# A change to a kernel

A Trainium2 kernel in Tile. Each change is traced through the code before it is run; then its result is given, and at the end why.

## The inputs

From the reference program:

~~~python
D_MODEL = 2048
BATCH = 1
SEQ = 512
DEPTH = 1
D_MIX = D_MODEL
D_RNN = D_MIX // 2
RNN_BLOCKS = 16
RNN_BLOCK = D_RNN // RNN_BLOCKS
CONV_WIDTH = 4
LRU_C = 8.0
MLA_HEADS = 8
QK_NOPE = 128
QK_ROPE = 64
V_HEAD = 128
D_ATT = MLA_HEADS * V_HEAD
Q_LORA = 512
KV_LORA = 512
ROPE_THETA = 10000.0
Q_BLOCK = 128
EPS = 1e-6
IN_SPLITS = (D_RNN, D_RNN, Q_LORA, KV_LORA, QK_ROPE, D_ATT)
D_IN = D_RNN + D_RNN + Q_LORA + KV_LORA + QK_ROPE + D_ATT
ADA_SCALE = 0.5
kernel_name = "hymba_rglru_mla_adaln_layer"
_drawn_inputs = setup_inputs
def setup_inputs(seed: int = 0) -> dict:
    key = jax.random.key(seed)
    ks = jax.random.split(key, 24)
    f32 = jnp.float32
    nrm = lambda k, shape, s: jax.random.normal(k, shape, f32) * s
    gain = lambda k, n: 1.0 + 0.02 * jax.random.normal(k, (DEPTH, n), f32)
    x = jax.random.normal(ks[0], (BATCH, SEQ, D_MODEL), f32)
    c = jax.random.normal(ks[1], (BATCH, D_MODEL), f32)
    offsets = jax.random.randint(ks[2], (BATCH, 1), 0, 1024, dtype=jnp.int32)
    positions = offsets + jnp.arange(SEQ, dtype=jnp.int32)[None, :]
    u = jax.random.uniform(ks[3], (DEPTH, D_RNN), f32, 0.9, 0.999)
    sl = u ** (1.0 / LRU_C)
    lru_lambda = jnp.log(sl) - jnp.log1p(-sl)
    return {
        "x": x,
        "c": c,
        "positions": positions,
        "w_ada": nrm(ks[4], (DEPTH, D_MODEL, 3 * D_MODEL), ADA_SCALE * D_MODEL ** -0.5),
        "b_ada": nrm(ks[5], (DEPTH, 3 * D_MODEL), 0.01),
        "w_in": nrm(ks[6], (DEPTH, D_MODEL, D_IN), D_MODEL ** -0.5),
        "conv_w": nrm(ks[7], (DEPTH, CONV_WIDTH, D_RNN), CONV_WIDTH ** -0.5),
        "conv_b": nrm(ks[8], (DEPTH, D_RNN), 0.01),
        "w_rg_a": nrm(ks[9], (DEPTH, RNN_BLOCKS, RNN_BLOCK, RNN_BLOCK), RNN_BLOCK ** -0.5),
        "b_rg_a": nrm(ks[10], (DEPTH, D_RNN), 0.01),
        "w_rg_x": nrm(ks[11], (DEPTH, RNN_BLOCKS, RNN_BLOCK, RNN_BLOCK), RNN_BLOCK ** -0.5),
        "b_rg_x": nrm(ks[12], (DEPTH, D_RNN), 0.01),
        "lru_lambda": lru_lambda,
        "q_a_norm": gain(ks[13], Q_LORA),
        "w_uq": nrm(ks[14], (DEPTH, Q_LORA, MLA_HEADS * (QK_NOPE + QK_ROPE)), Q_LORA ** -0.5),
        "kv_a_norm": gain(ks[15], KV_LORA),
        "w_ukv": nrm(ks[16], (DEPTH, KV_LORA, MLA_HEADS * (QK_NOPE + V_HEAD)), KV_LORA ** -0.5),
        "q_norm_nope": gain(ks[17], QK_NOPE),
        "q_norm_rope": gain(ks[18], QK_ROPE),
        "k_norm_nope": gain(ks[19], QK_NOPE),
        "k_norm_rope": gain(ks[20], QK_ROPE),
        "w_out": nrm(ks[21], (DEPTH, D_MIX, D_MODEL), D_MIX ** -0.5),
    }
def setup_inputs(seed=0):
    import zlib
    import numpy as np
    out = dict(_drawn_inputs(seed))
    spreads = {}
    factors = {'b_ada': 5.21,
     'conv_b': 8.0,
     'b_rg_a': 200.0,
     'b_rg_x': 64.0,
     'q_a_norm': 8.0,
     'w_uq': 3.6,
     'kv_a_norm': 8.0,
     'q_norm_nope': 8.0,
     'q_norm_rope': 8.0,
     'k_norm_nope': 8.0,
     'k_norm_rope': 8.0}
    for name, (base, spread) in spreads.items():
        noise = np.random.default_rng([zlib.crc32(name.encode()), seed]).standard_normal(out[name].shape)
        drawn = base * np.exp(spread * noise) if base else spread * noise
        out[name] = __import__('jax').numpy.asarray(drawn.astype(out[name].dtype))
    for name, factor in factors.items():
        out[name] = (out[name] * factor).astype(out[name].dtype)
    return out
~~~

## The kernel

This version passes the check below. Parts that the changes do not touch are left out, as marked.

~~~python
import itertools
import math
from contextlib import ExitStack, nullcontext
import numpy as np
import concourse.bass as bass
import concourse.bacc as bacc
import concourse.tile as tile
from concourse import mybir
from concourse.bass_utils import run_bass_kernel_spmd
F32 = mybir.dt.float32
F32R = mybir.dt.float32r
BF16 = mybir.dt.bfloat16
I32 = mybir.dt.int32
AF = mybir.ActivationFunctionType
ALU = mybir.AluOpType
AX = mybir.AxisListType
P = 128
S = 512
D = 2048
NK = D // P
NT = S // P
CHUNKS = ((0, 2), (2, 3), (5, 4), (9, 7))
EPS = 1e-6
MLA_H = 8
WIDE = (3, 2, 2)
NARROW = (3, 3, 3)
NPRE = 1
NPOST = 2
NF = 8
GROUP = (4, 2, 2, 1)
MORDER = tuple(range(8)) + tuple(range(20, 24)) + tuple(range(16, 20)) + tuple(range(8, 16)) + tuple(range(24, 32))
TK = (7, 10, 10, 10, 10)
GSTART = 22
NB0 = 0
NB1 = 1
P0 = 8
XA = 4
SETUP = (1, 2)
NACC = 6
GAHEAD = 5
GRATE = 1.7
BANKS = dict(u=(0, 1), f=(2,), sc=(4, 5), tp=(6,), op=(6,), tq=(7,), oa=(2, 3, 0, 1, 7, 4, 5, 6))
QUOTA = (13, 6, 5, 6, 10)
MAGIC = 12582912.0
C_BADA, C_CW, C_CB, C_BA, C_BX, C_LAM, C_QA, C_KVA, NVEC = 0, 48, 80, 88, 96, 104, 112, 116, 120
R_QN, R_KN, R_QR, R_KR, R_IF, R_ID, R_MK, NROW = 0, 128, 256, 320, 384, 416, 544, 672
TWO_PI = 2.0 * math.pi
def _cut(v, q):
    return round(v / q) * q
P1C = _cut(TWO_PI, 2.0 ** -9)
P2C = _cut(TWO_PI - P1C, 2.0 ** -21)
P3C = TWO_PI - P1C - P2C
def _mod2pi(v):
    return v - round(v / TWO_PI) * TWO_PI
C20, C8 = _mod2pi(2.0 ** 20), _mod2pi(256.0)
C20H, C8H = _cut(C20, 2.0 ** -9), _cut(C8, 2.0 ** -9)
INV_FREQ = np.array([
# ... lines 58 to 66 left out
def body(ctx, nc, tc, a):
    V, G, A, PE, DMA = nc.vector, nc.gpsimd, nc.scalar, nc.tensor, nc.sync
    last_tab = [None]
    def act(out, in_, func, **kw):
        return A.activation(out=out, in_=in_, func=func, **kw)
    def tab(out, in_, func, **kw):
        if last_tab[0] is None:
            i = act(out, in_, func, **kw)
        else:
            with tc.issue_after(last_tab[0]):
                i = act(out, in_, func, **kw)
        last_tab[0] = i.ins if hasattr(i, "ins") else i
        return i
    def stt(out, in0, scalar, in1, op0, op1, **kw):
        return V.scalar_tensor_tensor(out=out, in0=in0, scalar=scalar, in1=in1, op0=op0, op1=op1, **kw)
    mark = [None]
    def behind():
        return tc.issue_after(mark[0]) if mark[0] is not None else nullcontext()
    def ins_of(i):
        return i.ins if hasattr(i, "ins") else i
    def ts(o, i, s1, s2, o0, o1=None):
        if s2 is None:
            return V.tensor_scalar(out=o, in0=i, scalar1=s1, scalar2=None, op0=o0)
        return V.tensor_scalar(out=o, in0=i, scalar1=s1, scalar2=s2, op0=o0, op1=o1)
    def tt(o, x, y, op):
        return V.tensor_tensor(out=o, in0=x, in1=y, op=op)
    def split(hi, lo, src):
        act(hi, src, AF.Copy)
        tt(lo, src, hi.bitcast(F32), ALU.subtract)
    def mm(out, lhsT, rhs, start, stop, **kw):
        PE.matmul(out=out, lhsT=lhsT, rhs=rhs, start=start, stop=stop, **kw)
    def mm3(out, wh, wl, xh, xl, start, stop, **kw):
        mm(out, wh, xh, start, False, **kw)
        mm(out, wh, xl, False, False, **kw)
        mm(out, wl, xh, False, stop, **kw)
    def cols(i):
        return slice(i * P, (i + 1) * P)
    def mm_hi(out, wh, c0, xs, start):
        for i, (xh, xl) in enumerate(xs):
            mm(out, wh[:, cols(c0 + i)], xh, start and i == 0, False)
            mm(out, wh[:, cols(c0 + i)], xl, False, False)
    def mm_lo(out, wl, c0, xs, stop):
        for i, (xh, _) in enumerate(xs):
            mm(out, wl[:, cols(c0 + i)], xh, False, stop and i == len(xs) - 1)
    def mm3s(out, wh, wl, xs, start, stop):
        mm_hi(out, wh, 0, xs, start)
        mm_lo(out, wl, 0, xs, stop)
    def run(gen):
        for _ in gen:
            pass
    ctx.enter_context(tc.manual_schedule(engines={mybir.EngineType.SP}))
    cst = ctx.enter_context(tc.tile_pool(name="cst", bufs=1))
    pj = ctx.enter_context(tc.tile_pool(name="pj", bufs=1))
    big = ctx.enter_context(tc.tile_pool(name="big", bufs=1))
    psp = ctx.enter_context(tc.tile_pool(name="psp", bufs=1, space=bass.MemoryType.PSUM))
    wctx = ExitStack()
    WT = ("wraw", "whi", "wlo")
    wpool = [[wctx.enter_context(tc.tile_pool(name=t, bufs=1)) for t in WT], 2 * S, WIDE]
    p1ctx = ExitStack()
    p1 = p1ctx.enter_context(tc.tile_pool(name="p1", bufs=1))
    cyc = {}
    def banks(**kinds):
        for kind, lst in kinds.items():
            cyc[kind] = itertools.cycle(lst)
    def bank(kind, name):
        return psp.tile([P, S], F32, tag=f"b{next(cyc[kind])}", name=name)
    banks(mm=(0, 1, 2, 3, 4, 5), aux=(6, 7))
    def pjt(n, dt=F32, name=None):
        return pj.tile([P, S], dt, tag=f"pj{n}", name=name or f"pj{n}")
    def bigt(n, name, dt=F32):
        return big.tile([P, 2, S], dt, tag=f"B{n}", name=name)
    raws = itertools.cycle((None, None, None, 16, 17))
    def wtile(tag, name, dt=F32R):
        pools, n, bufs = wpool
        i = WT.index(tag)
        return pools[i].tile([P, n], dt, tag=tag, name=name, bufs=bufs[i])
    def wraw():
        n = next(raws) if wpool[1] > S and extra_raw[0] else None
        return wtile("wraw", "wraw", F32) if n is None else bigt(n, "wraw").rearrange("p k s -> p (k s)")
    extra_raw = [True]
    def wload(src, n):
        raw = wraw()
        DMA.dma_start(out=raw[:, :n], in_=src)
        hi, lo = wtile("whi", "whi"), wtile("wlo", "wlo")
        split(hi[:, :n], lo[:, :n], raw[:, :n])
        return hi, lo
    NB = 18
    vec = cst.tile([P, NVEC], F32, name="vec")
    row = cst.tile([P, NROW], F32, name="row")
    pos_i = p1.tile([P, NT], I32, name="pos_i")
    ident = row[:, R_ID:R_ID + P]
    ident_b = cst.tile([P, P], BF16, name="ident_b")
    mask_b = cst.tile([P, P], BF16, name="mask_b")
    ones = cst.tile([P, P], F32, name="ones")
    mhalf = cst.tile([P, 8], F32, name="mhalf")
    mod = cst.tile([P, 48], F32, name="mod")
    modh = cst.tile([P, 48], F32, name="modh")
    rl = cst.tile([P, 2, 2, NT], F32, name="rl")
    qtab = cst.tile([P, 2, NT, 64], F32, name="qtab")
    ktab = pjt(33, F32, "ktab").rearrange("p (f i c) -> p f i c", f=2, i=NT)
    sp8 = cst.tile([P, 8], F32, name="sp8")
    nsp8 = cst.tile([P, 8], F32, name="nsp8")
    kst_h = cst.tile([P, S], F32R, name="kst_h")
    kst_l = cst.tile([P, S], F32R, name="kst_l")
    crow = bigt(15, "crow")
    crow2 = bigt(14, "crow2")
    for i, t in enumerate((crow, crow2)):
        DMA.dma_start(out=t[0:1], in_=a["c"][:, i * 1024:(i + 1) * 1024])
    V.memset(ones, 1.0)
    G.memset(mhalf, -0.5)
    def rsq(out, ss, scale, n):
        G.tensor_scalar(out=out, in0=ss, scalar1=scale, scalar2=EPS, op0=ALU.mult, op1=ALU.add)
        G.tensor_tensor(out=out, in0=out, in1=mhalf[:, :n], op=ALU.pow)
    cb = p1.tile([P, 4, S], F32, name="cb")
    for q in range(4):
        cb_ps = bank("mm", "cb_ps")
        mm(cb_ps, ones[0:1, :], (crow, crow2)[q // 2][0:1, q % 2], True, True)
        tab(cb[:, q], cb_ps, AF.Silu)
    xt = {}
    xn = [0]
    def xslot(name):
        n = xn[0]
        xn[0] += 1
        return pjt((36, 37, 34, 35)[n % 4], F32, name)
    def xload(k, keep=False):
        xt[k] = pjt(34 + k, F32, f"x{k}") if keep else xslot(f"x{k}")
        DMA.dma_start(out=xt[k], in_=a["x"][k])
    an = [0]
    ttr_last = [None]
    def ttr(t, cv, j, first, last):
        with behind():
            ttr_last[0] = V.tensor_tensor_reduce(
                out=t, in0=t, in1=cv, op0=ALU.mult, op1=ALU.add, scale=1.0,
                scalar=vec[:, C_BADA + j:C_BADA + j + 1] if first else modh[:, j:j + 1],
                accum_out=(mod if last else modh)[:, j:j + 1])
    def ada(j, parts=1):
        t = p1.tile([P, 4, S], F32, tag="ada", name="ada", bufs=3)
        w = 4 // parts
        for n in range(parts):
            c = slice(n * w, (n + 1) * w)
            DMA.dma_start(out=t[:, c], in_=a["ada"][j][:, n * w * S:(n + 1) * w * S].rearrange("p (k s) -> p k s", k=w))
            ttr(t[:, c], cb[:, c], j, n == 0, n == parts - 1)
            yield
    def ada_late(j, cbt, ring):
        for hf in range(2):
            t = bigt(ring[an[0] % len(ring)], "ada")
            an[0] += 1
            DMA.dma_start(out=t, in_=a["ada"][j][:, hf * 1024:(hf + 1) * 1024].rearrange("p (k s) -> p k s", k=2))
            ttr(t, cbt[hf], j, hf == 0, hf == 1)
            yield
    def setup_rope():
        rt = bigt(12, "rt").rearrange("p k s -> p (k s)")
        tmp = lambda nm: rt[:, "abcde".index(nm) * P:("abcde".index(nm) + 1) * P]
        posf = p1.tile([P, NT], F32, tag="posf", name="posf")
        V.tensor_copy(out=posf, in_=pos_i)
        ang, nn, n2, xx, kk = tmp("a"), tmp("b"), tmp("c"), tmp("d"), tmp("e")
        for i in range(NT):
            ts(ang[:, i * 32:(i + 1) * 32], row[:, R_IF:R_IF + 32], posf[:, i:i + 1], None, ALU.mult)
        def rnd(o, i, s):
            ts(o, i, s, MAGIC, ALU.mult, ALU.add)
            ts(o, o, -MAGIC, None, ALU.add)
        def fma(o, i, s, o2):
            stt(o, i, s, o2, ALU.mult, ALU.add)
        rnd(nn, ang, 1.0 / 256.0)
        fma(ang, nn, -256.0, ang)
        rnd(n2, nn, 1.0 / 4096.0)
        fma(nn, n2, -4096.0, nn)
        ts(xx, n2, C20H, None, ALU.mult)
        fma(xx, nn, C8H, xx)
        rnd(kk, xx, 1.0 / TWO_PI)
        for c in (P1C, P2C, P3C):
            fma(xx, kk, -c, xx)
        fma(xx, n2, C20 - C20H, xx)
        fma(xx, nn, C8 - C8H, xx)
        rnd(kk, ang, 1.0 / TWO_PI)
        for c in (P1C, P2C, P3C):
            fma(ang, kk, -c, ang)
        tt(xx, xx, ang, ALU.add)
        rnd(kk, xx, 1.0 / TWO_PI)
        for c in (P1C, P2C, P3C):
            fma(xx, kk, -c, xx)
        ts(xx, xx, 3.1415925, -3.1415925, ALU.min, ALU.max)
        sn, cs = nn, n2
        tab(sn, xx, AF.Sin)
        tab(cs, xx, AF.Sin, scale=0.5)
        tt(cs, cs, cs, ALU.mult)
        ts(cs, cs, -2.0, 1.0, ALU.mult, ALU.add)
        sm = (128 + 64) ** -0.5
        ts(row[:, R_QN:R_QN + P], row[:, R_QN:R_QN + P], sm, None, ALU.mult)
        ts(row[:, R_QR:R_QR + 64], row[:, R_QR:R_QR + 64], sm, None, ALU.mult)
        for t, g0 in ((qtab, R_QR), (ktab, R_KR)):
            for f, sc in enumerate((cs, sn)):
                for hf in range(2):
                    gv = row[:, g0 + 32 * hf:g0 + 32 * hf + 32].rearrange("p (o c) -> p o c", o=1)
                    tt(t[:, f, :, 32 * hf:32 * hf + 32], sc.rearrange("p (i c) -> p i c", i=NT),
                       gv.broadcast_to([P, NT, 32]), ALU.mult)
        V.tensor_copy(out=ident_b, in_=ident)
        V.tensor_copy(out=mask_b, in_=row[:, R_MK:R_MK + P])
    def setup_sp():
        lam = vec[:, C_LAM:C_LAM + 8]
        tmp = lambda nm: p1.tile([P, 8], F32, tag="sp" + nm, name="sp" + nm)
        ab, s, y, y2, acc, rc = (tmp(x) for x in "abcdef")
        act(ab, lam, AF.Abs)
        tab(s, ab, AF.Sigmoid, scale=-1.0)
        ts(rc, s, -1.0, 2.0, ALU.mult, ALU.add)
        V.reciprocal(out=rc, in_=rc)
        tt(y, s, rc, ALU.mult)
        tt(y2, y, y, ALU.mult)
        V.memset(acc, 1.0 / 17.0)
        for kx in range(7, -1, -1):
            tt(acc, acc, y2, ALU.mult)
            ts(acc, acc, 1.0 / (2 * kx + 1), None, ALU.add)
        tt(acc, acc, y, ALU.mult)
        ts(rc, lam, -1.0, 0.0, ALU.mult, ALU.max)
        ts(rc, rc, 8.0, None, ALU.mult)
        stt(sp8, acc, 16.0, rc, ALU.mult, ALU.add)
        ts(nsp8, sp8, -1.0, None, ALU.mult)
    ss8 = p1.tile([P, 8], F32, name="ss8")
    sqj = bigt(13, "sqj").rearrange("p k s -> p (k s)")
    def xsq(i):
        for j in range(2):
            t = bigt(2 + 2 * i + j, "xtok").rearrange("p k s -> p (k s)")
            DMA.dma_start(out=t, in_=a["xtok"][i][:, j * 1024:(j + 1) * 1024])
            act(sqj, t, AF.Square, accum_out=ss8[:, j * 4 + i:j * 4 + i + 1])
            if j == 0:
                for k in range(KT0):
                    PE.transpose(xps[k][:, i * P:(i + 1) * P], t[:, k * P:(k + 1) * P], ident)
    hh, hl = {}, {}
    ada0 = [ada(16, 2), ada(0, 2)]
    KT0 = CHUNKS[0][1]
    DMA.dma_start(out=ident, in_=a["row"][:, R_ID:R_ID + P])
    xps = [bank("aux", "xps") for k in range(KT0)]
    for i in range(NT + 1):
        if i == XA:
            DMA.dma_start(out=vec, in_=a["vec"])
            ts(vec[:, 16:32], vec[:, 16:32], 1.0, None, ALU.add)
            run(ada0[0])
        if i < NT:
            xsq(i)
    for k in range(KT0):
        xt[k] = pjt(34 + k, F32, f"x{k}")
        V.tensor_copy(out=xt[k], in_=xps[k])
    rx = p1.tile([P, NT], F32, name="rx")
    G.tensor_tensor(out=rx, in0=ss8[:, 0:4], in1=ss8[:, 4:8], op=ALU.add)
    rsq(rx, rx, 1.0 / D, NT)
    rb_ps = bank("aux", "rb_ps")
    for i in range(NT):
        mm(rb_ps[:, i * P:(i + 1) * P], rx[:, i:i + 1].broadcast_to([P, P]), ident, True, True)
    rb = p1.tile([P, S], F32, tag="rb", name="rb")
    act(rb, rb_ps, AF.Copy)
    def make_h(k):
        if k >= CHUNKS[0][1]:
            xload(k)
            G.tensor_tensor(out=xt[k], in0=xt[k], in1=rb, op=ALU.mult)
        parts = 2 if k < KT0 else 1
        if k:
            yield from ada(16 + k, parts)
        yield from ada0[1] if k == 0 else ada(k, parts)
        x = xt[k]
        t = bigt(k, f"h{k}", F32R)
        hh[k], hl[k] = t[:, 0], t[:, 1]
        if k < CHUNKS[0][1]:
            stt(x, x, mod[:, 16 + k:17 + k], rb, ALU.mult, ALU.mult)
            ts(hh[k], x, mod[:, k:k + 1], None, ALU.add)
            i = stt(hl[k], x, mod[:, k:k + 1], hh[k].bitcast(F32), ALU.add, ALU.subtract)
            mark[0] = ins_of(i)
        else:
            act(hh[k], x, AF.Identity, scale=mod[:, 16 + k:17 + k], bias=mod[:, k:k + 1])
            act(x, x, AF.Identity, scale=mod[:, 16 + k:17 + k], bias=mod[:, k:k + 1])
            tt(hl[k], x, hh[k].bitcast(F32), ALU.subtract)
    run(make_h(0))
    NG = NF // 4
    wfs = {(k, n): bigt(6 + k * NG + n, "wfs", F32R) for k in range(KT0) for n in range(NG)}
    wfraw = {kn: pjt(16 + i, F32, "wfraw") for i, kn in enumerate(wfs)}
    def wf_load(k, n):
        raw = wfraw[k, n]
        DMA.dma_start(out=raw, in_=a["winf"][k, n])
        act(wfs[k, n][:, 0], raw, AF.Copy)
    def wf_lo(k, n):
        tt(wfs[k, n][:, 1], wfraw[k, n], wfs[k, n][:, 0].bitcast(F32), ALU.subtract)
    for n in range(NG):
        wf_load(0, n)
    los = iter(range(NG))
    for i, _ in enumerate(make_h(1)):
        if i >= NB0:
            with tc.issue_after(ins_of(ttr_last[0])):
                for n in itertools.islice(los, NB1):
                    wf_lo(0, n)
    for n in los:
        with behind():
            wf_lo(0, n)
    for n in range(NG):
        wf_load(1, n)
        with behind():
            wf_lo(1, n)
    DMA.dma_start(out=row[:, :R_ID], in_=a["row"][:, :R_ID])
    DMA.dma_start(out=row[:, R_MK:], in_=a["row"][:, R_MK:])
    DMA.dma_start(out=pos_i, in_=a["pos"])
    XR, GR, QC, KVC, GA, KR = 0, 8, 16, 20, 24, 32
    slot = {m: pjt(m) for m in range(33)}
    NCH = len(CHUNKS)
    def evac(ci, m, ps):
        if ci == 0:
            act(slot[m], ps, AF.Copy)
        else:
            tt(slot[m], ps, slot[m], ALU.add)
    def hs(ci):
        k0, kc = CHUNKS[ci]
        return [(hh[k], hl[k]) for k in range(k0, k0 + kc)]
    def proj_group(ci, g):
        kc, G = CHUNKS[ci][1], GROUP[ci]
        ms = MORDER[g * G:(g + 1) * G]
        wh, wl = wload(a[f"win{ci}"][g], G * kc * P)
        ps = [bank("mm", "pp") for _ in ms]
        for i in range(G):
            mm_hi(ps[i], wh, i * kc, hs(ci), True)
        for i, m in enumerate(ms):
            mm_lo(ps[i], wl, i * kc, hs(ci), True)
            evac(ci, m, ps[i])
    def proj_last(n, kind, parts):
        ps = bank(kind, "pp")
        kc = CHUNKS[LC][1]
        for k0, k1 in parts:
            wh, wl = wload(a[f"win{LC}"][n, :, k0 * P:k1 * P], (k1 - k0) * P)
            mm3s(ps, wh, wl, hs(LC)[k0:k1], k0 == 0, k1 == kc)
            if k1 == kc:
                evac(LC, MORDER[n], ps)
            yield
    def proj_first(ms):
        k0, kc = CHUNKS[0]
        ps = [bank("mm" if n < 6 else "aux", "pp") for n, m in enumerate(ms)]
        for k in range(k0, k0 + kc):
            for i, (w, h) in enumerate(((0, hh), (0, hl), (1, hh))):
                for n, m in enumerate(ms):
                    mm(ps[n], wfs[k, n // 4][:, w, (n % 4) * P:(n % 4 + 1) * P], h[k], k == k0 and i == 0, k == k0 + kc - 1 and i == 2)
        for n, m in enumerate(ms):
            evac(0, m, ps[n])
    def proj_kr(ci):
        k0, kc = CHUNKS[ci]
        ps = bank("mm", "pk")
        raw = wraw()
        DMA.dma_start(out=raw[:, :kc * 64], in_=a[f"wkr{ci}"])
        hl_ = wtile("whi", "wkhl")
        w3 = hl_[:, :kc * P].rearrange("p (k h c) -> p k h c", k=kc, h=2)
        r3 = raw[:, :kc * 64].rearrange("p (k c) -> p k c", k=kc)
        act(w3[:, :, 0], r3, AF.Copy)
        tt(w3[:, :, 1], r3, w3[:, :, 0].bitcast(F32), ALU.subtract)
        for i, (h, l) in enumerate(hs(ci)):
            mm(ps, hl_[:, cols(i)], h, i == 0, False)
            mm(ps, hl_[:, cols(i)], l, False, i == kc - 1)
        evac(ci, KR, ps)
    LC = NCH - 1
    for ci in range(LC):
        nk0, nkc = CHUNKS[ci + 1]
        hgen = itertools.chain.from_iterable(make_h(k) for k in range(nk0, nk0 + nkc))
        done = 0
        ng = 32 // GROUP[ci]
        g0 = NF // GROUP[ci] if ci == 0 else 0
        if ci == 0:
            proj_first(MORDER[:NF])
        for g in range(g0, ng):
            while done < 2 * nkc * (g + 1 - g0) // (ng - 1 - g0):
                next(hgen, None)
                done += 1
            if g == (g0 + ng) // 2:
                proj_kr(ci)
            proj_group(ci, g)
            if ci == SETUP[0] and g == SETUP[1]:
                with behind():
                    setup_rope()
            if ci == SETUP[0] and g == SETUP[1] + 3:
                setup_sp()
        run(hgen)
    p1ctx.close()
    extra_raw[0] = False
    rgctx = ExitStack()
    rg = rgctx.enter_context(tc.tile_pool(name="rg", bufs=1))
    LK0 = CHUNKS[-1][0]
    FREE = list(range(LK0)) + list(range(16, NB))
    kvt = [bigt(FREE[i], f"kvt{i}", F32R) for i in range(5)]
    XC = [FREE[5 + i] for i in range(4)]
    AL = [FREE[9 + i] for i in range(2)]
    xcn, aln = [0], [0]
    def half(tags, cnt, cache, name):
        n = cnt[0]
        cnt[0] += 1
        if n % 2 == 0:
            cache[0] = bigt(tags[(n // 2) % len(tags)], name)
        return cache[0][:, n % 2]
    xcc, alc = [None], [None]
    def tmp(name):
        return rg.tile([P, S], F32, tag="t", name=name, bufs=4)
    def rg_conv(m):
        w = lambda t: vec[:, C_CW + 8 * t + m:C_CW + 8 * t + m + 1]
        x = slot[XR + m]
        xc = half(XC, xcn, xcc, "xc")
        act(xc, x, AF.Identity, scale=w(3), bias=vec[:, C_CB + m:C_CB + m + 1])
        for s in (1, 2, 3):
            stt(xc[:, s:S], x[:, 0:S - s], w(3 - s), xc[:, s:S], ALU.mult, ALU.add)
        xs = rg.tile([P, 2, S], F32R, tag="xs", name="xs", bufs=2)
        xh, xl = xs[:, 0], xs[:, 1]
        split(xh, xl, xc)
        raw = rg.tile([P, 256], F32, tag="graw", name="graw", bufs=2)
        DMA.dma_start(out=raw, in_=a["wrg"][m])
        gh = rg.tile([P, 256], F32R, tag="gh", name="gh", bufs=2)
        gl = rg.tile([P, 256], F32R, tag="gl", name="gl", bufs=2)
# ... lines 473 to 477 left out
        tab(x, pr, AF.Sigmoid, bias=vec[:, C_BA + m:C_BA + m + 1])
        ig = tmp("ig")
        tab(ig, pi, AF.Sigmoid, bias=vec[:, C_BX + m:C_BX + m + 1])
        tt(xc, ig, xc, ALU.mult)
        return xc
    def rg_decay(m):
        r = slot[XR + m]
        al = half(AL, aln, alc, "al")
        tab(al, r, AF.Exp, scale=nsp8[:, m:m + 1])
        tab(r, r, AF.Tanh, scale=sp8[:, m:m + 1])
        a2 = tmp("a2")
        act(a2, al, AF.Square)
        stt(r, a2, 1.0, r, ALU.add, ALU.mult)
        return al
    def rg_scan(m, xc, al):
        r = slot[XR + m]
        tab(r, r, AF.Sqrt)
        tt(xc, r, xc, ALU.mult)
        V.tensor_tensor_scan(out=r, data0=al, data1=xc, initial=0.0, op0=ALU.mult, op1=ALU.add)
    def lat_stat(sq0, j, src):
        if j == 0:
            act(sq0, src, AF.Square)
            return
        sq = tmp("lsq")
        act(sq, src, AF.Square)
        tt(sq0, sq0, sq, ALU.add)
        if j == 3:
            ps = bank("aux", "lps")
            for i in range(NT):
                mm(ps[:, i:i + 1], sq0[:, i * P:(i + 1) * P], ones[:, 0:1], True, True)
            return ps
    def lat_fin(ps, which):
        ss = cst.tile([P, NT], F32, name=f"ls{which}")
        V.tensor_copy(out=ss, in_=ps[:, 0:NT])
        rsq(rl[:, which, 0, :], ss, 1.0 / 512.0, NT)
        tt(rl[:, which, 1, :], rl[:, which, 0, :], rl[:, which, 0, :], ALU.mult)
    def lat_split(hi, lo, src, gcol):
        act(hi, src, AF.Copy, scale=vec[:, gcol:gcol + 1])
        stt(lo, src, vec[:, gcol:gcol + 1], hi.bitcast(F32), ALU.mult, ALU.subtract)
# ... lines 517 to 521 left out
    def latent(m, base, which, hi, lo, gcol, cache=[None]):
        j = m - base
        if j == 0:
            cache[0] = rg.tile([P, S], F32, tag="lacc", name="lacc")
        lps = lat_stat(cache[0], j, slot[m])
        if j:
            hi[j] = pjt(m - 1, F32R, f"lat{m}")
        lat_split(hi[j], lo[j], slot[m], gcol + j)
        if j == 3:
            lat_fin(lps, which)
    def do_kr():
        tp = bank("aux", "krt")
        for i in range(NT):
            PE.transpose(tp[:, i * P:(i + 1) * P], slot[KR][:, i * P:(i + 1) * P], ident)
        t4 = tmp("kr4")
        act(t4, tp, AF.Copy)
        v4 = t4.rearrange("p (i h c) -> p i h c", i=NT, h=2)
        k_ = tmp("k_")
        k3 = k_[:, 0:256].rearrange("p (i c) -> p i c", i=NT)
        tt(k3, v4[:, :, 0], v4[:, :, 1], ALU.add)
        q3 = k_[:, 256:512].rearrange("p (i c) -> p i c", i=NT)
        act(q3, k3, AF.Square)
        sk = cst.tile([P, NT], F32, name="sk")
        V.tensor_reduce(out=sk, in_=q3, axis=AX.X, op=ALU.add)
        rsq(sk, sk, 1.0 / 64.0, NT)
        tt(k3, k3, sk.rearrange("p (i o) -> p i o", o=1).broadcast_to([P, NT, 64]), ALU.mult)
        ab = tmp("kab")
        A_ = ab[:, 0:256].rearrange("p (i c) -> p i c", i=NT)
        B_ = ab[:, 256:512].rearrange("p (i c) -> p i c", i=NT)
        tt(A_, k3, ktab[:, 0], ALU.mult)
        tt(B_, k3, ktab[:, 1], ALU.mult)
        tt(k3[:, :, 0:32], A_[:, :, 0:32], B_[:, :, 32:64], ALU.subtract)
        tt(k3[:, :, 32:64], B_[:, :, 0:32], A_[:, :, 32:64], ALU.add)
        eh = rg.tile([P, NT, 64], F32R, tag="eh", name="eh")
        act(eh, k3, AF.Copy)
        for dst in (kst_h, kst_l):
            tp = bank("aux", "ktp")
            e = tmp("ke").rearrange("p (i d c) -> p i d c", i=NT, d=2)
            for d in range(2):
                if dst is kst_h:
                    V.tensor_copy(out=e[:, :, d], in_=eh.bitcast(F32))
                else:
                    tt(e[:, :, d], k3, eh.bitcast(F32), ALU.subtract)
            for i in range(NT):
                PE.transpose(tp[:, i * P:(i + 1) * P], e[:, i].rearrange("p d c -> p (d c)"), ident)
            act(dst, tp, AF.Copy)
    yh, yl = {}, {}
    def fin_gr(m):
        yt = tmp("yt")
        tt(yt, slot[XR + m], slot[GR + m], ALU.mult)
        yh[m] = pjt(XR + m, F32R, f"yh{m}")
        yl[m] = pjt(GR + m, F32R, f"yl{m}")
        split(yh[m], yl[m], yt)
    banks(mm=(0, 1, 2, 3), aux=(4, 5, 6, 7))
    xcs, als = {}, {}
    for n, m in enumerate(MORDER[:24]):
        run(proj_last(n, "mm", ((0, 7),)))
        if n == 16:
            proj_kr(LC)
            do_kr()
        if n in (19, 23):
            for m in range(n - 19, n - 15):
                tab(slot[GR + m], slot[GR + m], AF.Silu)
            for m in range(n - 19, n - 15):
                fin_gr(m)
        if n in (4, 5):
            for t in (2 * n - 8, 2 * n - 7):
# ... lines 589 to 610 left out
    wpool[:] = [[ctx.enter_context(tc.tile_pool(name=t + "n", bufs=1)) for t in WT], S, NARROW]
    p3ctx = ExitStack()
    p3 = p3ctx.enter_context(tc.tile_pool(name="p3", bufs=1))
    HT = FREE[5:]
    banks(**BANKS)
    KT, QT = HT[0:3], HT[3:6]
    grp = {}
    def produce(g):
# ... lines 619 to 621 left out
        qp = [p3.tile([P, S], F32R, tag=f"qp{(2 * g + d) % 3}", name="qp") for d in range(2)]
# ... lines 623 to 638 left out
        def nope(pb, which, grow, dst):
            kt = [p3.tile([P, S], F32, tag="kt", name="kt", bufs=2) for _ in range(2)]
            s = p3.tile([P, 2, 4], F32, tag="hs", name="hs", bufs=2)
            for u in range(2):
                act(kt[u], pb[u], AF.Copy)
            for u in range(2):
                for q in range(4):
                    jk = p3.tile([P, P], BF16, tag="jk", name="jk")
# ... lines 647 to 668 left out
        def val(pb):
            for i in range(NT):
                for d in range(2):
                    c0 = (i % 2) * 256 + d * P
                    act(vt4[d][:, i], pb[i // 2][:, c0:c0 + P], AF.Copy, scale=rl[:, 0, 0, i:i + 1])
            yield
        def qpe():
# ... lines 676 to 680 left out
            qs = p3.tile([P, S], F32, tag="qa", name="qs")
# ... lines 682 to 686 left out
            o = p3.tile([P, S], F32, tag="qb", name="qo")
            act(o, tp, AF.Square)
            s = p3.tile([P, 8], F32, tag="hs8", name="hs8")
# ... lines 690 to 698 left out
            B_ = p3.tile([P, S], F32, tag="qa", name="qB")
# ... lines 700 to 706 left out
            oh = p3.tile([P, NT, 2, 64], F32R, tag="oh", name="oh", bufs=1)
            act(oh, o4, AF.Copy)
            yield
            for h in range(2):
                e = p3.tile([P, NT, 2, 64], F32, tag="qa", name="qe")
# ... lines 712 to 732 left out
    def attend(g):
        kT, qT, qp, vt4 = grp[g]
        for hd in range(2):
            h = 2 * g + hd
            PT = p3.tile([P, NT, S], F32, tag="PT", name="PT")
            def block(i):
# ... lines 739 to 747 left out
                nm = p3.tile([P, 1], F32, tag="nm", name="nm", bufs=4)
                sm = p3.tile([P, 1], F32, tag="sm", name="sm", bufs=4)
                V.tensor_reduce(out=nm, in_=sp[:, :n], axis=AX.X, op=ALU.max, negate=True)
                pr = p3.tile([P, S], F32, tag="pr", name="pr", bufs=2)
# ... lines 752 to 761 left out
            def pv():
# ... lines 763 to 766 left out
                yt = p3.tile([P, S], F32, tag="yt", name="yt")
# ... lines 768 to 771 left out
                (tab if h == MLA_H - 1 else act)(yh[8 + h], yt, AF.Copy)
                tt(yl[8 + h], yt, yh[8 + h].bitcast(F32), ALU.subtract)
                yield
            for i in range(NT):
                b = block(i)
                next(b)
                pipe.append(b)
                yield
            p = pv()
            next(p)
            pipe.append(p)
            yield
    YS = [QC + 3, KVC + 3, KR, 33, 34, KVC, KVC + 1, KVC + 2]
    ops = {}
    HV = [slice(0, S // 2), slice(S // 2, S)]
    def oproj(m, k0, k1, first, last, kind="oa"):
        halves = m == order[-1]
        if first:
            if halves:
                for i in range(2):
                    ops[m, i] = bank(kind, "oa")
            else:
                ops[m] = bank(kind, "oa")
        wh, wl = wload(a["wout"][m][:, k0 * P:k1 * P], (k1 - k0) * P)
        xs = [(yh[k], yl[k]) for k in range(k0, k1)]
        if halves:
            for i, t in enumerate(HV):
                mm3s(ops[m, i][:, t], wh, wl, [(xh[:, t], xl[:, t]) for xh, xl in xs], first, last)
        else:
            mm3s(ops[m], wh, wl, xs, first, last)
    cb2, acc = [], {}
    AT = list(range(LK0, 16))
    def load_c():
        for i in range(2):
            t = bigt(AT[5 + i], f"cbo{i}")
            DMA.dma_start(out=t, in_=a["c"].broadcast_to([P, D])[:, i * 1024:(i + 1) * 1024]
                          .rearrange("p (k s) -> p k s", k=2))
            cb2.append(t)
    silued, half, half3 = set(), set(), set()
    ring = AT[NACC // 2:5]
    order = list(range(NACC, NACC + 4)) + list(range(NACC)) + list(range(NACC + 4, 16))
    agen = itertools.chain.from_iterable(ada_late(32 + m, cb2, ring) for m in order)
    nada = [0]
    def gates(n):
        while nada[0] < min(32, n):
            next(agen)
            nada[0] += 1
    def paced():
        st = 0
        for n, _ in enumerate(fillers()):
            if cb2 and len(half) >= 0 and n >= GSTART:
                st += 1
                gates(int(st * GRATE))
            yield
    def fillers():
        for n, m in enumerate(MORDER[24:]):
            steps = proj_last(24 + n, "f", ((0, 4), (4, 7)))
            next(steps)
            yield
            next(steps)
            if n == 7:
                for mm_ in MORDER[24:]:
                    tab(slot[mm_], slot[mm_], AF.Silu)
                    silued.add(mm_)
            yield
# ... lines 837 to 872 left out
    def advance():
        for g_ in list(pipe):
            try:
                next(g_)
            except StopIteration:
                pipe.remove(g_)
    fill = paced()
    done = [0]
    def ticks(prod, att, n, quota):
# ... lines 882 to 886 left out
        for s in range(n):
            advance()
            want = -(-7 * (s + 1) // n) if prod is not None else 0
            while pc < want:
                next(prod, None)
                pc += 1
            if att is not None:
                next(att, None)
            while done[0] < f0 + quota * (s + 1) // n:
                next(fill, None)
                done[0] += 1
    ticks(produce(0), None, TK[0], QUOTA[0])
    for g in range(4):
        ticks(produce(g + 1) if g < 3 else None, attend(g), TK[g + 1], QUOTA[g + 1])
    while pipe:
        advance()
        next(fill, None)
    run(fill)
    p3ctx.close()
    gates(32)
    XRT = FREE[0:5] + [HT[i] for i in (0, 1, 3)]
    xo = {}
    def oload(mp):
        xo[mp] = bigt(XRT[mp], "xo")
        for d in range(2):
            DMA.dma_start(out=xo[mp][:, d], in_=a["x"][2 * mp + d])
    def ofin(m, ps):
        r = xo[m // 2][:, m % 2]
        for i, t in enumerate(HV if m == order[-1] else [slice(0, S)]):
            stt(r[:, t], (ps if m != order[-1] else ops[m, i])[:, t], mod[:, 32 + m:33 + m], r[:, t], ALU.mult, ALU.add)
            A.dma_start(out=a["out"][m][:, t], in_=r[:, t])
    for n in range(GAHEAD):
        oload(order[2 * n] // 2)
    for m in order[4 + NPRE:4 + NPRE + NPOST]:
        oproj(m, 8, 12, True, False)
        half.add(m)
    for n, m in enumerate(order):
        ks = [(15, 16)] if m in half3 else [(12, 16)] if m in half else [(8, 12), (12, 16)]
        if m not in acc and m not in half:
            ks = [(0, 4), (4, 8)] + ks
        for k0, k1 in ks:
            oproj(m, k0, k1, k0 == 0 or (m in acc and k0 == 8), k1 == 16)
        if n % 2 == 0 and n // 2 + GAHEAD < 8:
            oload(order[2 * (n // 2 + GAHEAD)] // 2)
        if m in acc:
            tt(acc[m], ops[m], acc[m], ALU.add)
            ofin(m, acc[m])
        else:
            ofin(m, ops.get(m))
def _layout(x, c, positions, w_ada, b_ada, w_in, conv_w, conv_b, w_rg_a, b_rg_a, w_rg_x, b_rg_x, lru_lambda,
            q_a_norm, w_uq, kv_a_norm, w_ukv, q_norm_nope, q_norm_rope, k_norm_nope, k_norm_rope, w_out):
    f = np.float32
    con = np.ascontiguousarray
    d = {}
    d["x"] = con(x[0].T).reshape(NK, P, S)
    d["xtok"] = con(x[0]).reshape(NT, P, D)
    d["c"] = con(c).reshape(1, D)
    d["pos"] = con(positions[0].reshape(NT, P).T)
    d["ada"] = con(w_ada[0].T).reshape(48, P, D)
    w = w_in[0]
    cols = np.concatenate([w[:, 0:2048], w[:, 2048:2560], w[:, 2560:3072], w[:, 3136:4160]], axis=1)
    c4 = cols.reshape(NK, P, 32, P)
    c4 = c4[:, :, list(MORDER)]
    for ci, (k0, kc) in enumerate(CHUNKS):
        G = GROUP[ci]
        t = c4[k0:k0 + kc].reshape(kc, P, 32 // G, G, P)
        d[f"win{ci}"] = con(t.transpose(2, 1, 3, 0, 4)).reshape(32 // G, P, G * kc * P)
    kc = CHUNKS[0][1]
    d["winf"] = con(c4[:kc, :, :NF].reshape(kc, P, NF // 4, 4 * P).transpose(0, 2, 1, 3))
    kr4 = w[:, 3072:3136].reshape(NK, P, 64)
    for ci, (k0, kc) in enumerate(CHUNKS):
        d[f"wkr{ci}"] = con(kr4[k0:k0 + kc].transpose(1, 0, 2)).reshape(P, kc * 64)
    g = np.zeros((8, P, 2, P), f)
    for m in range(8):
        for gi, wr in enumerate((w_rg_a[0], w_rg_x[0])):
            for b in range(2):
                g[m, b * 64:(b + 1) * 64, gi, b * 64:(b + 1) * 64] = wr[2 * m + b]
    d["wrg"] = g.reshape(8, P, 256)
    uk = w_ukv[0].reshape(2, 2, P, 4, 2, 2, P)
    t = uk.transpose(3, 0, 2, 1, 5, 4, 6)
    d["wuk"] = con(t[:, :, :, :, 0].transpose(0, 2, 1, 3, 4, 5)).reshape(4, P, 1024)
    d["wuv"] = con(t[:, :, :, :, 1].transpose(0, 2, 1, 3, 4, 5)).reshape(4, P, 1024)
    uq = w_uq[0].reshape(2, 2, P, 4, 2, 192).transpose(3, 0, 2, 1, 4, 5)
    d["wqn"] = con(uq[..., 0:128].transpose(0, 2, 1, 3, 4, 5)).reshape(4, P, 1024)
    uq2 = w_uq[0].reshape(4, P, 4, 2, 192).transpose(2, 1, 0, 3, 4)
    d["wqp"] = con(uq2[..., 128:192]).reshape(4, P, 512)
    d["wout"] = con(w_out[0].reshape(16, P, 16, P).transpose(2, 1, 0, 3)).reshape(16, P, 2048)
    v = np.zeros((P, NVEC), f)
    v[:, 0:48] = b_ada[0].reshape(48, P).T
    v[:, C_CW:C_CW + 32] = conv_w[0].reshape(4, 8, P).transpose(2, 0, 1).reshape(P, 32)
    for col, arr in ((C_CB, conv_b), (C_BA, b_rg_a), (C_BX, b_rg_x), (C_LAM, lru_lambda)):
        v[:, col:col + 8] = arr[0].reshape(8, P).T
# ... lines 979 to 989 left out
def kernel(**inputs):
    arrays = _layout(**{k: np.asarray(v) for k, v in inputs.items()})
    nc = bacc.Bacc("TRN2", target_bir_lowering=False, num_devices=1, dynamic_dma_scratch_size=1024)
    a = {k: nc.dram_tensor("in_" + k, v.shape, mybir.dt.from_np(v.dtype), kind="ExternalInput").ap()
         for k, v in arrays.items()}
    a["out"] = nc.dram_tensor("out", (16, P, S), F32, kind="ExternalOutput").ap()
    with tile.TileContext(nc, schedule_with_timeline_sim=True) as tc:
        with ExitStack() as ctx:
            body(ctx, nc, tc, a)
    r = run_bass_kernel_spmd(nc, [{"in_" + k: v for k, v in arrays.items()}], core_ids=[0])
    o = np.asarray(r.results[0]["out"]).reshape(D, S)
    return np.ascontiguousarray(o.T).reshape(1, S, D)
~~~

## The check

Each version is built for the chip and then run in the instruction-level simulator with its race detector on. The run must end, and the outputs must be finite and agree with the reference within bounds. A version can fail by a data race, a semaphore race, a deadlock, NaN or inf, wrong values, a read of memory that it has not written, or a refusal by the build. The simulator fills memory that was never written with NaN and refuses most reads of bytes that still belong to an earlier tile. Tile gives a tile its slot at its first write; tiles of one tag take their slots in the order in which the code first writes them, while other ready work may be reordered; a deadlock over slots is found when the kernel is built.

## Change 1, to the kernel above

~~~diff
--- before.py
+++ after.py
@@ -34,8 +34,9 @@
 NB0 = 0
 NB1 = 1
 P0 = 8
-XA = 4
-SETUP = (1, 2)
+XA = (0, 6)
+SQ0 = (0, 5, 10, 15)
+SETUP = (0, 2)
 NACC = 6
 GAHEAD = 5
 GRATE = 1.7
@@ -153,7 +154,7 @@
     NB = 18
     vec = cst.tile([P, NVEC], F32, name="vec")
     row = cst.tile([P, NROW], F32, name="row")
-    pos_i = p1.tile([P, NT], I32, name="pos_i")
+    pos_i = cst.tile([P, NT], I32, name="pos_i")
     ident = row[:, R_ID:R_ID + P]
     ident_b = cst.tile([P, P], BF16, name="ident_b")
     mask_b = cst.tile([P, P], BF16, name="mask_b")
@@ -168,29 +169,31 @@
     nsp8 = cst.tile([P, 8], F32, name="nsp8")
     kst_h = cst.tile([P, S], F32R, name="kst_h")
     kst_l = cst.tile([P, S], F32R, name="kst_l")
-    crow = bigt(15, "crow")
-    crow2 = bigt(14, "crow2")
-    for i, t in enumerate((crow, crow2)):
-        DMA.dma_start(out=t[0:1], in_=a["c"][:, i * 1024:(i + 1) * 1024])
+    c4 = p1.tile([4, S], F32, name="c4")
+    DMA.dma_start(out=c4, in_=a["c"])
+    id4 = p1.tile([4, 4], F32, name="id4")
+    DMA.dma_start(out=id4, in_=a["row"][0:4, R_ID:R_ID + 4])
     V.memset(ones, 1.0)
     G.memset(mhalf, -0.5)
     def rsq(out, ss, scale, n):
         G.tensor_scalar(out=out, in0=ss, scalar1=scale, scalar2=EPS, op0=ALU.mult, op1=ALU.add)
         G.tensor_tensor(out=out, in0=out, in1=mhalf[:, :n], op=ALU.pow)
     cb = p1.tile([P, 4, S], F32, name="cb")
+    ch, cl = (p1.tile([4, S], F32R, name=f"c4{n}") for n in "hl")
+    sel = p1.tile([4, 4, P], F32R, name="sel")
+    V.tensor_copy(out=sel, in_=id4.rearrange("p (q o) -> p q o", o=1).broadcast_to([4, 4, P]))
+    tab(c4, c4, AF.Silu)
+    split(ch, cl, c4)
+    cps = [bank("mm", "cb_ps") for _ in range(4)]
+    for r in (ch, cl):
+        for q in range(4):
+            mm(cps[q], sel[:, q], r, r is ch, r is cl)
     for q in range(4):
-        cb_ps = bank("mm", "cb_ps")
-        mm(cb_ps, ones[0:1, :], (crow, crow2)[q // 2][0:1, q % 2], True, True)
-        tab(cb[:, q], cb_ps, AF.Silu)
+        if q % 2:
+            act(cb[:, q], cps[q], AF.Copy)
+        else:
+            V.tensor_copy(out=cb[:, q], in_=cps[q])
     xt = {}
-    xn = [0]
-    def xslot(name):
-        n = xn[0]
-        xn[0] += 1
-        return pjt((36, 37, 34, 35)[n % 4], F32, name)
-    def xload(k, keep=False):
-        xt[k] = pjt(34 + k, F32, f"x{k}") if keep else xslot(f"x{k}")
-        DMA.dma_start(out=xt[k], in_=a["x"][k])
     an = [0]
     ttr_last = [None]
     def ttr(t, cv, j, first, last):
@@ -215,9 +218,9 @@
             ttr(t, cbt[hf], j, hf == 0, hf == 1)
             yield
     def setup_rope():
-        rt = bigt(12, "rt").rearrange("p k s -> p (k s)")
-        tmp = lambda nm: rt[:, "abcde".index(nm) * P:("abcde".index(nm) + 1) * P]
-        posf = p1.tile([P, NT], F32, tag="posf", name="posf")
+        rt = [pjt(34 + i, F32, f"rt{i}") for i in range(2)]
+        tmp = lambda nm: rt["abcde".index(nm) // 4][:, cols("abcde".index(nm) % 4)]
+        posf = cst.tile([P, NT], F32, name="posf")
         V.tensor_copy(out=posf, in_=pos_i)
         ang, nn, n2, xx, kk = tmp("a"), tmp("b"), tmp("c"), tmp("d"), tmp("e")
         for i in range(NT):
@@ -264,7 +267,7 @@
         V.tensor_copy(out=mask_b, in_=row[:, R_MK:R_MK + P])
     def setup_sp():
         lam = vec[:, C_LAM:C_LAM + 8]
-        tmp = lambda nm: p1.tile([P, 8], F32, tag="sp" + nm, name="sp" + nm)
+        tmp = lambda nm: cst.tile([P, 8], F32, name="sp" + nm)
         ab, s, y, y2, acc, rc = (tmp(x) for x in "abcdef")
         act(ab, lam, AF.Abs)
         tab(s, ab, AF.Sigmoid, scale=-1.0)
@@ -281,43 +284,43 @@
         ts(rc, rc, 8.0, None, ALU.mult)
         stt(sp8, acc, 16.0, rc, ALU.mult, ALU.add)
         ts(nsp8, sp8, -1.0, None, ALU.mult)
-    ss8 = p1.tile([P, 8], F32, name="ss8")
-    sqj = bigt(13, "sqj").rearrange("p k s -> p (k s)")
-    def xsq(i):
-        for j in range(2):
-            t = bigt(2 + 2 * i + j, "xtok").rearrange("p k s -> p (k s)")
-            DMA.dma_start(out=t, in_=a["xtok"][i][:, j * 1024:(j + 1) * 1024])
-            act(sqj, t, AF.Square, accum_out=ss8[:, j * 4 + i:j * 4 + i + 1])
-            if j == 0:
-                for k in range(KT0):
-                    PE.transpose(xps[k][:, i * P:(i + 1) * P], t[:, k * P:(k + 1) * P], ident)
     hh, hl = {}, {}
+    KT0 = CHUNKS[0][1]
     ada0 = [ada(16, 2), ada(0, 2)]
-    KT0 = CHUNKS[0][1]
-    DMA.dma_start(out=ident, in_=a["row"][:, R_ID:R_ID + P])
-    xps = [bank("aux", "xps") for k in range(KT0)]
-    for i in range(NT + 1):
-        if i == XA:
-            DMA.dma_start(out=vec, in_=a["vec"])
-            ts(vec[:, 16:32], vec[:, 16:32], 1.0, None, ALU.add)
+    ss_ps = bank("aux", "ss_ps")
+    def xload(i):
+        if i in (0, 7):
+            for d in range(2):
+                xt[2 * i + d] = pjt((34, 36)[i // 7] + d, F32, f"x{2 * i + d}")
+                DMA.dma_start(out=xt[2 * i + d], in_=a["xp"][i][:, d * S:(d + 1) * S])
+        else:
+            t = bigt(8 + i, "xp")
+            DMA.dma_start(out=t, in_=a["xp"][i].rearrange("p (d s) -> p d s", d=2))
+            xt[2 * i], xt[2 * i + 1] = t[:, 0], t[:, 1]
+    sums = [None]
+    def xsq(k):
+        sq = p1.tile([P, S], F32, tag="sq", name="sq", bufs=4)
+        act(sq, xt[k], AF.Square)
+        if k in SQ0:
+            sums[0] = sq
+        else:
+            tt(sums[0], sums[0], sq, ALU.add)
+        if k + 1 in SQ0 or k == NK - 1:
+            mm(ss_ps, ones, sums[0], k < SQ0[1], k == NK - 1)
+    DMA.dma_start(out=vec, in_=a["vec"])
+    ts(vec[:, 16:32], vec[:, 16:32], 1.0, None, ALU.add)
+    for i in range(NK // 2):
+        if i == XA[0]:
             run(ada0[0])
-        if i < NT:
-            xsq(i)
-    for k in range(KT0):
-        xt[k] = pjt(34 + k, F32, f"x{k}")
-        V.tensor_copy(out=xt[k], in_=xps[k])
-    rx = p1.tile([P, NT], F32, name="rx")
-    G.tensor_tensor(out=rx, in0=ss8[:, 0:4], in1=ss8[:, 4:8], op=ALU.add)
-    rsq(rx, rx, 1.0 / D, NT)
-    rb_ps = bank("aux", "rb_ps")
-    for i in range(NT):
-        mm(rb_ps[:, i * P:(i + 1) * P], rx[:, i:i + 1].broadcast_to([P, P]), ident, True, True)
+        if i == XA[1]:
+            next(ada0[1])
+        xload(i)
+        for d in range(2):
+            xsq(2 * i + d)
     rb = p1.tile([P, S], F32, tag="rb", name="rb")
-    act(rb, rb_ps, AF.Copy)
+    ts(rb, ss_ps, 1.0 / D, EPS, ALU.mult, ALU.add)
+    ts(rb, rb, -0.5, None, ALU.pow)
     def make_h(k):
-        if k >= CHUNKS[0][1]:
-            xload(k)
-            G.tensor_tensor(out=xt[k], in0=xt[k], in1=rb, op=ALU.mult)
         parts = 2 if k < KT0 else 1
         if k:
             yield from ada(16 + k, parts)
@@ -325,18 +328,17 @@
         x = xt[k]
         t = bigt(k, f"h{k}", F32R)
         hh[k], hl[k] = t[:, 0], t[:, 1]
-        if k < CHUNKS[0][1]:
-            stt(x, x, mod[:, 16 + k:17 + k], rb, ALU.mult, ALU.mult)
+        stt(x, x, mod[:, 16 + k:17 + k], rb, ALU.mult, ALU.mult)
+        if k < KT0:
             ts(hh[k], x, mod[:, k:k + 1], None, ALU.add)
-            i = stt(hl[k], x, mod[:, k:k + 1], hh[k].bitcast(F32), ALU.add, ALU.subtract)
+        else:
+            act(hh[k], x, AF.Identity, bias=mod[:, k:k + 1])
+        i = stt(hl[k], x, mod[:, k:k + 1], hh[k].bitcast(F32), ALU.add, ALU.subtract)
+        if k < KT0:
             mark[0] = ins_of(i)
-        else:
-            act(hh[k], x, AF.Identity, scale=mod[:, 16 + k:17 + k], bias=mod[:, k:k + 1])
-            act(x, x, AF.Identity, scale=mod[:, 16 + k:17 + k], bias=mod[:, k:k + 1])
-            tt(hl[k], x, hh[k].bitcast(F32), ALU.subtract)
     run(make_h(0))
     NG = NF // 4
-    wfs = {(k, n): bigt(6 + k * NG + n, "wfs", F32R) for k in range(KT0) for n in range(NG)}
+    wfs = {(k, n): bigt(4 + k * NG + n, "wfs", F32R) for k in range(KT0) for n in range(NG)}
     wfraw = {kn: pjt(16 + i, F32, "wfraw") for i, kn in enumerate(wfs)}
     def wf_load(k, n):
         raw = wfraw[k, n]
@@ -431,11 +433,6 @@
             if g == (g0 + ng) // 2:
                 proj_kr(ci)
             proj_group(ci, g)
-            if ci == SETUP[0] and g == SETUP[1]:
-                with behind():
-                    setup_rope()
-            if ci == SETUP[0] and g == SETUP[1] + 3:
-                setup_sp()
         run(hgen)
     p1ctx.close()
     extra_raw[0] = False
@@ -576,6 +573,10 @@
     xcs, als = {}, {}
     for n, m in enumerate(MORDER[:24]):
         run(proj_last(n, "mm", ((0, 7),)))
+        if n == SETUP[0]:
+            setup_rope()
+        if n == SETUP[1]:
+            setup_sp()
         if n == 16:
             proj_kr(LC)
             do_kr()
@@ -804,8 +805,7 @@
     def load_c():
         for i in range(2):
             t = bigt(AT[5 + i], f"cbo{i}")
-            DMA.dma_start(out=t, in_=a["c"].broadcast_to([P, D])[:, i * 1024:(i + 1) * 1024]
-                          .rearrange("p (k s) -> p k s", k=2))
+            DMA.dma_start(out=t, in_=a["c"][2 * i:2 * i + 2].rearrange("(o k) s -> o k s", o=1).broadcast_to([P, 2, S]))
             cb2.append(t)
     silued, half, half3 = set(), set(), set()
     ring = AT[NACC // 2:5]
@@ -908,8 +908,7 @@
     xo = {}
     def oload(mp):
         xo[mp] = bigt(XRT[mp], "xo")
-        for d in range(2):
-            DMA.dma_start(out=xo[mp][:, d], in_=a["x"][2 * mp + d])
+        DMA.dma_start(out=xo[mp], in_=a["xp"][mp].rearrange("p (d s) -> p d s", d=2))
     def ofin(m, ps):
         r = xo[m // 2][:, m % 2]
         for i, t in enumerate(HV if m == order[-1] else [slice(0, S)]):
@@ -938,9 +937,8 @@
     f = np.float32
     con = np.ascontiguousarray
     d = {}
-    d["x"] = con(x[0].T).reshape(NK, P, S)
-    d["xtok"] = con(x[0]).reshape(NT, P, D)
-    d["c"] = con(c).reshape(1, D)
+    d["xp"] = con(x[0].T.reshape(8, 2, P, S).transpose(0, 2, 1, 3)).reshape(8, P, 2 * S)
+    d["c"] = con(c).reshape(4, S)
     d["pos"] = con(positions[0].reshape(NT, P).T)
     d["ada"] = con(w_ada[0].T).reshape(48, P, D)
     w = w_in[0]
~~~

### Trace

1. The diff in order.
   - Constants: `XA = (0, 6)`, new `SQ0`, `SETUP = (0, 2)`.
   - `pos_i` moves from `p1` to `cst`.
   - `crow`/`crow2` (tags B15, B14) give way to `c4`, `id4`, `ch`, `cl`, `sel` in `p1`. The broadcast of c becomes eight matmuls into banks 0 to 3.
   - `xslot` and the old `xload` go.
   - `setup_rope` temporaries move to pj34 and pj35, with `posf` in `cst`.
   - `setup_sp` temporaries move to `cst`.
   - The `xtok`/transpose block goes, with the load of `ident`. New are `ss_ps` (b6), an `xload` into pj34 to pj37 and B9 to B14, and `sq` with `bufs=4`.
   - `rb` is computed on the Vector engine.
   - `make_h` loses its load and shares one `stt`.
   - `wfs` moves from B6..B9 to B4..B7.
   - The setups move into the last projection loop.
   - `load_c`, `oload` and `_layout` follow the new `c` and `xp`.

2. Broadcast of c. `a["c"]` is (4, 512) and `c4` is [4, S], so the shapes agree. `sel[p, q, :]` is the 4x4 identity spread over 128 columns. `mm(cps[q], sel[:, q], r, r is ch, r is cl)` contracts over 4 partitions and gives row q on all 128 partitions. Each of the four groups sits in its own bank, starting with `ch` and ending with `cl`, so no start flag clears another group's bits. Engines are legal: the PSUM readers are ScalarE and VectorE.

3. Sum of squares. With `SQ0 = (0, 5, 10, 15)`, k=0 makes `sums`, k=1..4 add to it, and k=4 issues the matmul with start true (4 < 5). Matmuls follow at k=9 and k=14 without start, and k=15 is its own sum and stops. Could `sq` deadlock, as `sums` pins one of four slots? Four added tiles pass through the other three slots. Each is read once by its `tt` and then free, and slots come from a free pool, so k=4 can take the slot of k=1. Closed by `tt(sums[0], sums[0], sq, ALU.add)`.

4. New x slots. i=0 gives x0, x1 in pj34, pj35; i=7 gives x14, x15 in pj36, pj37. i=1..6 give B9..B14 holding x2..x13. Later `bigt(k, f"h{k}")` reuses them: h9 takes B9 after `make_h(2)` and `make_h(3)` have read x2 and x3. h12 takes B12 after x8 and x9 are used. h14 takes B14 after x12 and x13. In every case the old readers come earlier in program order, so no cycle forms.

5. `wfs` in B4..B7. They are read in `proj_first`, traced before `hgen` steps into `make_h(2..4)`; h4 on B4 comes after. h5..h7 come in the next chunk. `rt` in pj34 and pj35 follows the last reads of x0 and x1. `"abcde".index("e")` is 4, giving `rt[1]` at `cols(0)`, in bounds.

6. Who writes `ident` now? It is `row[:, 416:544]`. The line `DMA.dma_start(out=ident, in_=a["row"][:, R_ID:R_ID + P])` is removed. The remaining loads are `row[:, :R_ID]` (0 to 416) and `row[:, R_MK:]` (544 on). `id4` is a separate 4x4 tile. So no printed line writes columns 416 to 544. `V.tensor_copy(out=ident_b, in_=ident)` and the transposes in `do_kr` still read them. This is a read of unwritten memory, if the kernel builds and runs.

7. Space, as `p1` grows visibly, per partition in bytes. The pools `cst`, `pj`, `big`, W and `p1` are open together; `rg` opens only after `p1ctx.close()`.
   - pj: tags 0..37, 38 x 2048 = 77824.
   - big: tags 0..17, 18 x 4096 = 73728.
   - W: `WIDE = (3, 2, 2)` tiles of 1024 words, 7 x 4096 = 28672.
   - cst before: vec 480, row 2688, ident_b and mask_b 512, ones 512, mhalf 32, mod and modh 384, rl 64, qtab 2048, sp8 and nsp8 64, kst 4096, and 48 for the later statistics: 10928.
   - p1 before: cb 8192, ada 3 x 8192 = 24576, rb 2048, small tiles about 320: 35136.
   - Total before: 226288. The Trainium skill (SBUF) gives 224 KiB active per partition, 229376 bytes; the kernel asks for `dynamic_dma_scratch_size=1024`, so about 228352 can be used. The passing version fits with about 2 KB left, which agrees with its having passed.

8. The same sum afterwards. `p1` holds c4 2048 (a [4, S] tile still reserves its bytes on all partitions), id4 about 32, cb 8192, ch and cl 4096, sel 4 x 128 x 4 = 2048, ada 24576, sq 4 x 2048 = 8192, rb 2048: 51232. `cst` gains pos_i, posf and six sp tiles, about 224 or a little more with padding: about 11152. Total: 77824 + 73728 + 28672 + 11152 + 51232 = 242608.

9. Does anything shrink to pay for it? pj34..37 are still named by the new `xload`; B9..B14 are still h tags; B15 is still h15; B16 and B17 are still used by `raws`. `WIDE` and the ada `bufs=3` are unchanged. Only ss8, rx and other small tiles leave `p1`. The shortfall is 242608 - 229376 = 13232 bytes even against the whole active partition. Left-out lines can only add tags, not remove these. The suspicion holds: allocation cannot place all the pools.

10. Remaining places. `load_c` takes two rows of the (4, S) array and broadcasts them to [P, 2, S], equal to the old halves. `oload` reads `xp[mp]` as [P, 2, S], which matches `_layout`: pair, partition, d, s. `setup_sp` runs at n=2; the exact placing of `rg_decay` is in left-out lines 589 to 610. The Trainium skill does not say whether the Vector engine's scalar `pow` is legal; the verdict does not need it.

11. Weighing. Two faults stand: about 13 KB too much SBUF while `p1` is open, met when the kernel is built, and the identity columns that nothing loads, met only when running. The first is certain on every schedule and comes earlier. The forecast is a refusal by the build for lack of space, with the unwritten read of `ident` as the next in line.

Verdict before the run: the build refuses it (chance of passing: 2 in 100).

### Result

The version was refused by the build.

~~~text
ValueError: Not enough space for pool "p1" with 50.03125 kb per partition, max_allocated=0 in MemoryType.SB. There was 35.875 kb per partition left
  Pool allocated at kernel.py:127
  line 995, in kernel: with ExitStack() as ctx:
~~~

## Trying a fix

Steps 7 to 9 found it: "p1" wants 50.03125 kb, their 51232 bytes, against 35.875 kb left. The c tiles and `sq` can move to idle pj slots; distinct tags keep the pinned `sums` from blocking. Step 6's unloaded `ident` columns need their load back too.

~~~diff
--- before.py
+++ after.py
@@ -170,5 +170,5 @@
     kst_h = cst.tile([P, S], F32R, name="kst_h")
     kst_l = cst.tile([P, S], F32R, name="kst_l")
-    c4 = p1.tile([4, S], F32, name="c4")
+    c4 = pjt(20, F32, "c4")[0:4]
     DMA.dma_start(out=c4, in_=a["c"])
     id4 = p1.tile([4, 4], F32, name="id4")
@@ -180,6 +180,6 @@
         G.tensor_tensor(out=out, in0=out, in1=mhalf[:, :n], op=ALU.pow)
     cb = p1.tile([P, 4, S], F32, name="cb")
-    ch, cl = (p1.tile([4, S], F32R, name=f"c4{n}") for n in "hl")
-    sel = p1.tile([4, 4, P], F32R, name="sel")
+    ch, cl = (pjt(21 + i, F32R, f"c4{n}")[0:4] for i, n in enumerate("hl"))
+    sel = pjt(23, F32R, "sel")[0:4].rearrange("p (q c) -> p q c", q=4)
     V.tensor_copy(out=sel, in_=id4.rearrange("p (q o) -> p q o", o=1).broadcast_to([4, 4, P]))
     tab(c4, c4, AF.Silu)
@@ -300,5 +300,5 @@
     sums = [None]
     def xsq(k):
-        sq = p1.tile([P, S], F32, tag="sq", name="sq", bufs=4)
+        sq = pjt(k, F32, "sq")
         act(sq, xt[k], AF.Square)
         if k in SQ0:
@@ -362,6 +362,5 @@
         with behind():
             wf_lo(1, n)
-    DMA.dma_start(out=row[:, :R_ID], in_=a["row"][:, :R_ID])
-    DMA.dma_start(out=row[:, R_MK:], in_=a["row"][:, R_MK:])
+    DMA.dma_start(out=row, in_=a["row"])
     DMA.dma_start(out=pos_i, in_=a["pos"])
     XR, GR, QC, KVC, GA, KR = 0, 8, 16, 20, 24, 32
~~~

Moving 16384 bytes leaves `p1` at 34848 bytes, 34.03 kb, under the 35.875 kb left. The tags pj0 to pj15 and pj20 to pj23 are otherwise first written by `evac`, after all these reads, so no slot wait closes a cycle. One load now fills all of `row`, `ident` included. What remains is the Vector engine's `pow`, the slightly larger `cst` beside the later pools, and the left-out lines around `rg_decay`. Chance of passing: 80 in 100.

The patched version was refused by the build.

~~~text
DOES NOT COMPILE: (TensorScalarPtr: I-208)Source Kernel "kernel:"File "kernel.py",line 90 [INTERNAL_ERROR] [NCC_IXCG864] ISA check failed
 6# 0x0000558C51CEE59B in bin/walrus_driver
[cut]
~~~

### A second try, on top of the first

The space refusal is gone; another fault that it hid now shows. The build rejects a `TensorScalarPtr`, I-208, at line 90 with "ISA check failed"; the trace is cut after it and names no operation. Counted from the printed code, line 90 is the `V.tensor_scalar` of `ts` taken when `s2` is None. The change adds one call there whose operation no earlier call used: `ts(rb, rb, -0.5, None, ALU.pow)`. The other such calls use mult, add or forms that passed before. The kernel's working power is in `rsq`: a GpSimd `tensor_tensor` with an exponent tile. A repair must take that route for `rb`, with 512 exponents where `mhalf` has 8. The preceding `ts` reads PSUM and has to stay on the Vector engine, since GpSimd cannot access PSUM.

~~~diff
--- before.py
+++ after.py
@@ -320,5 +320,7 @@
     rb = p1.tile([P, S], F32, tag="rb", name="rb")
     ts(rb, ss_ps, 1.0 / D, EPS, ALU.mult, ALU.add)
-    ts(rb, rb, -0.5, None, ALU.pow)
+    mhs = pjt(24, F32, "mhs")
+    G.memset(mhs, -0.5)
+    G.tensor_tensor(out=rb, in0=rb, in1=mhs, op=ALU.pow)
     def make_h(k):
         parts = 2 if k < KT0 else 1
~~~

The power becomes the operation and engine that `rsq` already passes with, on dense operands of equal shape, and it reads only SBUF. Tag pj24 is idle until slot 24 is written by `evac`, and its memset waits for nothing, so space and order stay as they were. The cut message leaves room for another refused instruction, and nothing after the build has yet been run: values, races and the left-out lines around `rg_decay` remain open. Chance of passing: 84 in 100.

The patched version passed the check.

The run confirms both build refusals cured for the check; nothing was run on a chip. Between the two runs only the power call and its exponent tile differ, so that edit is tested alone. It shows that this route suffices, not that a repair must take it. Nor did the preceding `ts` have to stay on the Vector engine: it only had to stay off GpSimd, since ScalarE can read PSUM too. The joined `row` load is not: no run had the other edits without it. The patch keeps the change's aims but gives up an all-Vector `rb`: the power is a GpSimd step between Vector steps, with an extra tile and memset.

## Why change 1 failed

The message gives the rule for space: a pool must fit in what the other open pools leave. Before the change, `crow`, `crow2` and `sqj` sat on shared `big` tags that exist anyway, so they cost `p1` nothing. Those tags all stay, while the tiles that take over their work, `c4`, `id4`, `ch`, `cl`, `sel` and `sq`, take new room in `p1`.

The second rule comes from the two runs of patched versions: the build refuses the single-scalar Vector `tensor_scalar` with `ALU.pow` and accepts the GpSimd `tensor_tensor` with the exponents in a tile. The old code was protected because `rx` took its power through `rsq`, which has that form. The runs do not separate the engine from the instruction form. The space refusal came first and hid this one.

On a chip. The build refuses this version, so no program exists and nothing reaches a chip.

The trace in hindsight. The forecast of a refusal for lack of space was right. Steps 7 to 9 decided it and hold; step 9's shortfall was a lower bound against the whole active partition.

Step 11's list of faults was incomplete. The next one met was the Vector `pow` that step 10 had left open, and it too is a refusal by the build. Step 6's fault agrees with the printed code, since nothing loads `row[:, R_ID:R_MK]` in the failing version. The patched version loads all of `row`, so it lacks that fault, whose effect was not run. Step 10 also left the placing of `rg_decay` to left-out lines; the patched version passed with the setups where the change put them.

To carry over. When a change adds tiles to a nearly full SBUF pool, multiply each new tag's per-partition bytes by its `bufs`, counting a 4-row tile at full width, and credit a removed tile only if its tag disappears or, where it was the tag's largest tile, shrinks. When it also moves an operation to another engine or instruction form, look for a passing use of that same form.
